# A change to a kernel

A Trainium2 kernel in raw Bass. Each change is traced through the code before it is run; then its result is given, and at the end why.

## The inputs

From the reference program:

~~~python
D_MODEL = 1024
BATCH = 1
SEQ = 512
DEPTH = 1
CHUNK = 64
QBLK = 128
MEM_LEN = 256
EPS = 1e-6
POOL_WIDTH = D_MODEL // 4
POOL_GROUPS = 4
POOL_GDIM = POOL_WIDTH // POOL_GROUPS
POOL_WINDOWS = (2, 4, 8, 16)
RWKV_WIDTH = D_MODEL // 4
RWKV_HEAD = 64
RWKV_HEADS = RWKV_WIDTH // RWKV_HEAD
D_DECAY_LORA = 64
D_AAA_LORA = 64
D_GATE_LORA = 128
RWKV_COLS = 3 * RWKV_WIDTH + D_DECAY_LORA + D_AAA_LORA + D_GATE_LORA
RWKV_SPLITS = tuple(int(i) for i in np.cumsum(
    [RWKV_WIDTH, RWKV_WIDTH, RWKV_WIDTH, D_DECAY_LORA, D_AAA_LORA]))
RWKV_GN_EPS = 64e-5
DIFF_WIDTH = D_MODEL // 2
DIFF_HEADS = 4
DIFF_VDIM = DIFF_WIDTH // DIFF_HEADS
DIFF_QK = DIFF_VDIM // 2
DIFF_COLS = 3 * DIFF_WIDTH
P_IN = POOL_WIDTH + RWKV_COLS + DIFF_COLS
XA_HEADS = 4
XA_HEAD = D_MODEL // XA_HEADS
D_FF = 2816
CONV_W = 3
F32 = jnp.float32
SGU_CHUNK = 128
SGU_GROUPS = 4
SGU_GROUP_DIM = 128
SGU_WIDTH = SGU_GROUPS * SGU_GROUP_DIM
N_HEADS = 8
HEAD_DIM = 64
IDX_HEADS = 8
IDX_DIM = 64
def setup_inputs(seed=0):
    out = dict(first_inputs(seed))
    for name, value in second_inputs(seed + 1).items():
        if name != "x":
            out[name + "_2"] = value
    for name, value in third_inputs(seed + 2).items():
        if name != "x":
            out[name + "_3"] = value
    return out
def setup_inputs(seed=0):
    import zlib
    import numpy as np
    out = dict(_drawn_inputs(seed))
    spreads = {}
    factors = {'xa_norm_g': 4.752, 'mem_norm_g': 3.297, 'xa_q_norm': 3.771, 'xa_k_norm': 4.059}
    for name, (base, spread) in spreads.items():
        noise = np.random.default_rng([zlib.crc32(name.encode()), seed]).standard_normal(out[name].shape)
        drawn = base * np.exp(spread * noise) if base else spread * noise
        out[name] = __import__('jax').numpy.asarray(drawn.astype(out[name].dtype))
    for name, factor in factors.items():
        out[name] = (out[name] * factor).astype(out[name].dtype)
    return out
~~~

## The kernel

This version passes the check below. Parts that the changes do not touch are left out, as marked.

~~~python
from contextlib import ExitStack, contextmanager
import math
import numpy as np
import concourse.bass as bass
from concourse import mybir
F32 = mybir.dt.float32
F32R = mybir.dt.float32r
ALU = mybir.AluOpType
ACT = mybir.ActivationFunctionType
AX = mybir.AxisListType.X
P = 128
D = 1024
KT = D // P
S = 512
# ... lines 15 to 22 left out
HD = 64
C3 = 88
NC3 = T3 // C3
# ... lines 26 to 32 left out
TOPK = 128
NEG = -1.0e30
# ... lines 35 to 58 left out
    ident = np.eye(P)
# ... lines 60 to 94 left out
    causal = np.where(i[None, :] <= i[:, None], 0.0, NEG)
    causal88 = np.zeros((P, 2 * C3))
    causal88[:C3, :C3] = np.where(np.arange(C3)[None, :] <= np.arange(C3)[:, None], 0.0, NEG)
    parts = {"c_square": sq, "c_levels_r": lr, "c_levels_g": lg, "c_recip_count": recip_count,
             "c_chunk_keep": chunk_keep, "c_gdn_keep": gdn_keep, "c_dist": dist, "c_cos": cos, "c_sin": sin,
             "c_causal": causal, "c_causal88": causal88}
# ... lines 101 to 135 left out
        at = slice(j * D // of, (j + 1) * D // of)
# ... lines 137 to 143 left out
        at = slice(j * D // of, (j + 1) * D // of)
# ... lines 145 to 148 left out
    def lo_upto(self, eng, n):
        while self.lo_next <= min(n, self.total - 1):
            self.split_lo(eng, self.lo_next)
            self.lo_next += 1
# ... lines 153 to 169 left out
    def __init__(self, K, ctx, steps, rows, shape, norm=None, parts=ROW_PARTS, at=None, split=0):
        self.parts, self.split = parts, split
        self.norm, self.tiles = norm, shape[0] if len(shape) > 1 else 1
        self.nc, self.slabs, self.rows, self.steps, self.n0 = K.nc, K.slabs, rows, steps, K.slabs.n
# ... lines 174 to 217 left out
    def ahead_lo(self, dve, steps):
        for i in steps:
            self.slabs.lo_upto(dve, self.n0 + min(i + 2, self.steps))
            if i + self.parts < self.steps:
                self._rows_lo(dve, i + self.parts)
# ... lines 223 to 232 left out
def warm(K, bank, count, cols=512):
    for _ in range(count):
        K.nc.tensor.matmul(K.ps[:, bank, 0:cols], K.ident, K.sq[:, 0:cols], start=True, stop=True)
class Chain:
    def __init__(self, eng, sem):
        self.eng, self.sem, self.n = eng, sem, 0
# ... lines 239 to 242 left out
class Core:
    def __init__(self, nc, ctx, stream, total):
        self.nc, self.ctx = nc, ctx
        self.ps = ctx.enter_context(nc.psum_tensor("ps", [P, 8, 512], F32))
        self.slabs = Slabs(nc, ctx, stream, total)
# ... lines 248 to 251 left out
        self.xn = ctx.enter_context(nc.sbuf_tensor("xn", [P, KT, T3], F32))
        self.eps = ctx.enter_context(nc.sbuf_tensor("eps", [P, 7], F32))
        self.ident, self.ones, self.blk, self.rot, self.upper = (self.sq[:, n * P:(n + 1) * P] for n in range(5))
# ... lines 255 to 259 left out
        self.count, self.in_use, self.cleared = 0, [], []
    def sem(self, name):
        self.count += 1
        self.in_use.append(self.nc.alloc_semaphore(name=f"{name}_{self.count}"))
        return self.in_use[-1]
# ... lines 265 to 272 left out
        self.cleared, self.in_use = self.in_use, []
# ... lines 274 to 279 left out
    def pick(self, h, n, rows=8):
        return self.ident[0:rows, h:h + 1].to_broadcast((rows, n))
    def buf(self, ctx, name, shape, dtype=F32):
        self.count += 1
        return ctx.enter_context(self.nc.sbuf_tensor(f"{name}_{self.count}", shape, dtype))
    def next_at(self):
        return -(-self.nc.sbuf_base // WORD) * WORD
    def over(self, name, shape, at):
        return self.nc.alloc_sbuf_tensor_at(name, shape, F32R, offset=at)
    def at(self, name, shape, at):
        return self.nc.alloc_sbuf_tensor_at(name, shape, F32, offset=at)
# ... lines 291 to 293 left out
        both = ctx.enter_context(self.nc.sbuf_tensor(f"{name}_{self.count}", [P, skipped // 4 + 2 * words], F32R))
        return [both[:, skipped // 4 + n * words:skipped // 4 + (n + 1) * words] for n in range(2)]
    def moving(self, ctx, name, shape, pitch=0, at=OPERAND_AT):
# ... lines 297 to 299 left out
    rows = space[:, 0:math.prod(shape[:-1]) * pitch].rearrange("p (r n) -> p r n", n=pitch)[:, :, 0:shape[-1]]
# ... lines 301 to 328 left out
    def __init__(self, K, ctx, src, dst, gain, cols, arrived=None):
        self.arrived = arrived
        self.K, self.src, self.dst, self.gain, (self.lo, self.hi) = K, src, dst, gain, cols
# ... lines 332 to 340 left out
        K, nc = self.K, self.K.nc
# ... lines 342 to 346 left out
        for rows, a, b in self.lots:
            nc.scalar.activation(self.rstd[0:rows, a:b], K.ps[0:rows, 3 + a:3 + b, 0], ACT.Sqrt, bias=K.eps_col[0:rows, :], scale=1.0 / D).then_inc(self.rooted, 1)
    def tensor(self, pe):
        K, nc = self.K, self.K.nc
# ... lines 351 to 360 left out
        K, nc = self.K, self.K.nc
# ... lines 362 to 377 left out
def norm_stage(K, src, dst, gain, cols, transfers=None):
# ... lines 379 to 396 left out
def residual_norm(K, ctx, gain, cols, arrived=None):
    return Norm(K, ctx, lambda k: K.h[:, k, :], lambda k: K.xn[:, k, :], gain, cols, arrived)
class Group:
    def __init__(self, feed, banks, first, steps, filled, filled_before=0, joint=False):
        self.feed, self.banks, self.first, self.steps, self.filled, self.joint = feed, banks, first, steps, filled, joint
        self.before = filled_before
# ... lines 403 to 435 left out
    def __init__(self, K, ctx, gain, n, scale=None, known=False, arrived=None, src=None, like=None, apart=False, at=OPERAND_AT):
        self.K, self.n, self.arrived, self.bias = K, n, arrived, K.eps_col
# ... lines 438 to 455 left out
        K = self.K
        self.gain, self.split, self.known, self.before = gain, split, known, None
# ... lines 458 to 461 left out
        self.split, self.before = True, before
# ... lines 463 to 472 left out
        self.K.nc.vector.scalar_tensor_tensor(out=self.lo[:, k], in0=self.shaped(self.src(k)), scalar=self.K.vec(self.gain, k),
                                              in1=self.hi[:, k].bitcast(F32), op0=ALU.mult, op1=ALU.subtract).then_inc(self.lo_ready, 1)
# ... lines 475 to 486 left out
        K = self.K
# ... lines 488 to 492 left out
        K = self.K
        act.wait_ge(self.summed, 1)
        for rows, a, b in self.lots:
# ... lines 496 to 498 left out
        for rows, a, b in self.lots:
            self.K.nc.vector.reciprocal(self.rstd[0:rows, a:b], self.rstd[0:rows, a:b]).then_inc(self.inverted, 1)
    def spreads(self, pe):
        K = self.K
# ... lines 503 to 508 left out
        K = self.K
# ... lines 510 to 515 left out
        self.h, self.gains, self.bias = K.h, gains, K.eps_squared
# ... lines 517 to 521 left out
        self.K.nc.vector.scalar_tensor_tensor(out=self.lo[:, k, META:T3], in0=self.h[:, k, 0:S], scalar=self.gains.both[:, k:k + 1],
                                              in1=self.hi[:, k, META:T3].bitcast(F32), op0=ALU.mult, op1=ALU.subtract).then_inc(self.lo_ready, 1)
# ... lines 524 to 549 left out
        self.K, self.ins, self.meta = K, ins, K.xn[:, :, 0:META]
        self.both, self.weight = (K.buf(ctx, f"carried_{n}", [P, KT]) for n in ("gains", "weight"))
# ... lines 552 to 554 left out
        K, nc = self.K, self.K.nc
# ... lines 556 to 565 left out
        self.K, self.h, self.to, self.rows, self.factor = K, K.h, K.xn, rows, factor
# ... lines 567 to 616 left out
    def __init__(self, K, rows, name, tiles, banks, behind=0, early=False, first=0):
        self.K, self.nc, self.slabs, self.rows, self.tiles, self.count = K, K.nc, K.slabs, rows, tiles, tiles + behind
        self.n = rows.n
        self.n0 = K.slabs.n
        K.slabs.n += self.count
        self.halves = [(0, self.n)] if self.n <= 512 else [(0, self.n // 2), (self.n // 2, self.n)]
        self.cut, self.first = banks, first
# ... lines 624 to 638 left out
    def product(self, pe, i, at=None, beside=None):
        slabs, rows, n = self.slabs, self.rows, self.n0 + i
        at = self.tile(i) if at is None else at
# ... lines 642 to 678 left out
        rows, slabs = self.rows, self.slabs
# ... lines 680 to 700 left out
        rows, slabs = self.rows, self.slabs
# ... lines 702 to 718 left out
    def ahead_lo(self, dve, i):
        self.slabs.lo_upto(dve, self.n0 + min(i + 3, self.count + 1))
class Ffn(Columns):
    def __init__(self, K, ctx, name, rows, ups, downs, parts=None):
# ... lines 723 to 732 left out
    def ahead_lo(self, dve, i):
        self.slabs.lo_upto(dve, self.n0 + min(i + 3, self.count))
    def tensor(self, pe):
        slabs, rows, nc = self.slabs, self.rows, self.nc
# ... lines 737 to 781 left out
    def add_residual(self, dve, cols, then=None):
# ... lines 783 to 808 left out
        self.K, self.then = K, then
# ... lines 810 to 820 left out
        feed, then = self.feed, self.then
# ... lines 822 to 832 left out
        K, feed, then = self.K, self.feed, self.then
# ... lines 834 to 843 left out
        self.K, self.minus_lambda, self.ins = K, minus_lambda, ins
# ... lines 845 to 867 left out
        self.K, self.u, self.y, self.ins, self.w = K, pool_u, y, ins, w
# ... lines 869 to 872 left out
        self.arrived, self.chain = K.sem("pool_arrived"), K.sem("pool_chain")
# ... lines 874 to 899 left out
        K = self.K
# ... lines 901 to 903 left out
        K = self.K
# ... lines 905 to 908 left out
def front_1_stage(K, y, pool_u, z, V, diff_qk, diff_v, dist, minus_lambda, pooled, ins):
    nc = K.nc
    POOL, QK, DV, TILES = 8, 10, 18, 22
# ... lines 912 to 924 left out
        rows = Rows(K, local, "mix_norm_g", S, arrived=K.x_arrived)
        cols = Columns(K, rows, "mix1", TILES, 6)
# ... lines 927 to 1177 left out
        self.K, self.nc, self.groups, self.sets = K, K.nc, groups, sets
# ... lines 1179 to 1182 left out
        at = flat[g * SQUARE:(g + 1) * SQUARE, n * self.per * self.unit + g * SQUARE:]
# ... lines 1184 to 1189 left out
        nc, rows = self.nc, self.groups * SQUARE
# ... lines 1191 to 1210 left out
        nc, rows = self.nc, self.groups * SQUARE
# ... lines 1212 to 1222 left out
def rwkv_chunk_stage(K, V, tok, out, ins):
    nc = K.nc
    (_, a_t, b_t, k_t, r_t, _, _) = V
    (a_tok, v_tok) = tok
    (x1, x2, rbk) = out
    rb, rk = rbk[0:CH], rbk[CH:P]
    PAIRS, LOTS = 2, 4
# ... lines 1230 to 1241 left out
        arrived, zeroed, b_zeroed, a_zeroed, unit_set, chain, a_ready, b_ready, r_ready, placed, ak_masked, rb_masked, w_filled, w_out, zh_filled, turned_h, zh_out, invh_out, dh_filled, low_out, low_ready, x_filled = (K.sem(f"rwkv_{n}") for n in (
            "masks_arrived", "blocks_zeroed", "b_zeroed", "A_zeroed", "unit_set", "chunk_chain", "a_blocks_ready", "b_blocks_ready", "r_blocks_ready",
            "inverses_placed", "ak_masked", "rb_masked", "w_filled", "w_out", "zh_filled", "turned_h", "zh_out", "invh_out", "dh_filled", "low_out", "low_ready", "x_filled"))
# ... lines 1245 to 1500 left out
def rwkv_scan_stage(K, V, tok, mats, y, memory):
# ... lines 1502 to 1505 left out
    PAIRS = 2
    with ExitStack() as local:
# ... lines 1508 to 1512 left out
        u_filled, u_ready, s_filled, s_ready, y_filled, y_out, chain, cleared = (K.sem(n) for n in (
# ... lines 1514 to 1667 left out
def head_norm_stage(K, groups, beside, jobs, tile_rows, tile_count):
# ... lines 1669 to 1679 left out
    with ExitStack() as local:
# ... lines 1681 to 1700 left out
        def take(e, n):
            src, place, t0, k = lots[n]
# ... lines 1703 to 1711 left out
        with K.stage() as block:
            @block.tensor
            def _(pe):
# ... lines 1715 to 1734 left out
                def spreads(n):
# ... lines 1736 to 1741 left out
                    for i, (a, b) in enumerate(token_tiles(n)):
                        if heads == 1:
                            value = rstd[0:b - a, n, i:i + 1].to_broadcast((b - a, P))
                        else:
                            value = pair[0:b - a, n % 2, i].rearrange("p h r -> p (h r)")
# ... lines 1747 to 1761 left out
            def _(act):
                for at in range(0, firsts[G], 2):
                    nc.scalar.activation(square[:, at, 0:sources[at].shape[-1]], sources[at], ACT.Square).then_inc(squared, 1)
                def roots(n):
                    _, _, width, times = groups[n]
                    act.wait_ge(summed, n + 1)
                    for rows, a, b in shares(n):
                        nc.scalar.activation(rstd[0:rows, n, a:b], sums_at(n, rows, a, b), ACT.Sqrt, bias=K.eps_times[times][0:rows, :], scale=times / width).then_inc(rooted, 1)
# ... lines 1770 to 1789 left out
            def _(dve):
# ... lines 1791 to 1808 left out
                for n in range(G + 2):
                    if n < G:
                        inverses(n)
                    if n >= 2:
                        applications(n - 2)
# ... lines 1814 to 1820 stand in the diff
    kmax = units[0][2]
    value_rows = value_rows or rows
    flat = K.ps[:].rearrange("p b n -> p (b n)")
    dts = (width + P - 1) // P
    drows = P if paired else min(width, P)
# ... lines 1826 to 1832 left out
    with ExitStack() as local:
        p = K.buf(local, "probs", [P, KEEP, parts, kmax * rows])
        s = K.buf(local, "scores", [P, 2, parts, kmax * rows]) if bias else None
# ... lines 1836 to 1841 stand in the diff
            lo = (u % 2) * 1024 + part * 512
            return flat[0:rows, lo:lo + n]
        def stream(sp):
            if woven:
                woven.sync(sp)
# ... lines 1847 to 1849 left out
        with K.stage() as block:
# ... lines 1851 to 1854 left out
            def _(pe):
                def score(u):
                    keys = units[u][2] * rows
                    if u >= 2:
                        pe.wait_ge(exped if bias is None else maxed, parts * (u - 1))
# ... lines 1860 to 1889 left out
                def values(u):
# ... lines 1891 to 1894 left out
                    for d in range(dts):
                        for t in range(kt):
                            last = nc.tensor.matmul(K.ps[0:drows, 6 + u % 2, d * rows:(d + 1) * rows], value(h, t, d), pT[0:value_rows, u % depth, t, :], start=t == 0, stop=t == kt - 1)
# ... lines 1898 to 1903 stand in the diff
                        woven.tensor(pe, n)
            @block.vector
            def _(dve):
                link = Chain(dve, chain)
                def maxima(u):
                    keys = units[u][2] * rows
# ... lines 1910 to 1949 left out
            def _(act):
# ... lines 1951 to 1959 left out
                def turned_out(u):
                    kt = units[u][2]
                    act.wait_ge(turned, u + 1)
                    if u >= depth:
                        act.wait_ge(o_filled, (u - depth) // 2 + 1 if paired else u - 1)
# ... lines 1965 to 1968 left out
                def out_pair(u):
                    m = u // 2
                    if u % 2:
                        act.wait_ge(o_filled, m + 1)
                        nc.scalar.activation(place(units[u], 0), K.ps[0:P, 6 + m % 2, 0:rows], ACT.Copy).then_inc(o_out, 1)
                def out(u):
                    act.wait_ge(o_filled, u + 1)
# ... lines 1976 to 1981 stand in the diff
                    turn(n, EXP, exps)
                    turn(n, TURN_OUT, turned_out)
                    turn(n, OUT, out_pair if paired else out)
                    if woven:
                        woven.scalar(act, n)
            @block.gpsimd
# ... lines 1988 to 1993 stand in the diff
                    pp = p[0:rows, u % KEEP]
                    inv = stat[0:rows, u % KEEP, 0, 3:4]
                    if parts == 1:
                        nc.gpsimd.tensor_scalar(pp[:, 0, 0:keys], pp[:, 0, 0:keys], inv, None, ALU.mult).then_inc(p_ready, 1)
                    else:
                        nc.gpsimd.tensor_scalar(factors[0:rows, u % KEEP, :], K.ident[0:rows, 0:rows], inv, None, ALU.mult).then_inc(spread, 1)
def mixer_1(K, y, ins):
    nc = K.nc
    with ExitStack() as mix:
        z = K.buf(mix, "rwkv_z", [P, 8, 1 + S])
        with ExitStack() as rec:
# ... lines 2005 to 2008 left out
            with ExitStack() as early:
# ... lines 2010 to 2012 left out
                minus_lambda = K.buf(early, "minus_lambda", [P, 1])
# ... lines 2014 to 2016 left out
                with ExitStack() as att:
                    biases = K.buf(att, "diff_bias", [P, 4, S])
                    units = [(h, i, i + 1) for h in range(4) for i in range(4)]
# ... lines 2020 to 2022 left out
                    def scores(unit, part, lo, hi, to):
# ... lines 2024 to 2026 left out
                    attention_stage(K, units, P, scores, lambda h, t, d: diff_v[:, t, h * P:(h + 1) * P],
                                    lambda unit, d: y[:, 4 + unit[0], unit[1] * P:(unit[1] + 1) * P],
                                    bias=lambda unit: biases[:, unit[0], (3 - unit[1]) * P:4 * P],
# ... lines 2030 to 2049 left out
def cross_front_stage(K, rows, q, k, y):
    nc = K.nc
    TILES = KT
    LANES = {2: [("k", 0)], 3: [("k", 1)], 4: [("q", 0)], 5: [("q", 1), ("k", 2)], 6: [("q", 2), ("k", 3)], 7: [("q", 3)]}
    line = [lane for i in sorted(LANES) for lane in LANES[i]]
    place = {lane: n for n, lane in enumerate(line)}
    with ExitStack() as local:
# ... lines 2057 to 2063 left out
        def width(lane):
# ... lines 2065 to 2067 left out
        with K.stage() as block:
# ... lines 2069 to 2096 left out
            def _(act):
# ... lines 2098 to 2104 left out
                def square_root(lane):
# ... lines 2106 to 2110 left out
                    nc.scalar.activation(root[:, n % 2, 0:width(lane)], K.ps[:, 6 + n % 2, 0:width(lane)], ACT.Sqrt,
                                         bias=K.eps_times[times], scale=times / (4 * HD)).then_inc(rooted, 1)
# ... lines 2113 to 2147 left out
def cross_attention(K, rows, o, k, v, ins):
    nc = K.nc
    with ExitStack() as xa:
        q = K.buf(xa, "xa_q", [P, KT, S])
        cross_front_stage(K, rows, q, k, o)
        def scores(unit, part, lo, hi, to):
# ... lines 2154 to 2160 left out
def conv_ffn_1(K, rows, y, then):
    nc = K.nc
    with ExitStack() as local:
# ... lines 2164 to 2170 left out
        conv, gelu, chain, multiplied = (K.sem(n) for n in ("conv_done", "gelu_done", "conv_chain", "ffn_multiplied"))
# ... lines 2172 to 2284 left out
def front_2_stage(K, sgu, rows, u, vg, q, v, k, k_odd, qi, ki, wi, scores, spare, ins):
# ... lines 2286 to 2300 left out
    place = {lane: n for n, lane in enumerate(line)}
    table, part, relu = spare[:, 0:2, :], spare[:, 2:4, :], spare[:, 4:6, :]
    wide_w = spare[:, 6, :]
    with ExitStack() as local:
        cols = Columns(K, rows, "front2", SLABS, 6)
        causal = K.buf(local, "causal", [P, P])
# ... lines 2307 to 2505 left out
def gates_select_stage(K, rows, gate, scores, mask, spare, ins):
    nc = K.nc
    TILES, ROUNDS, SHORT = 16, TOPK // 8, 6
    above, equal, work = spare[:, 0, :], spare[:, 1, :], spare[:, 2, :]
    with ExitStack() as local:
        cols = Columns(K, rows, "gates2", TILES, 8)
        causal = K.buf(local, "causal", [P, P])
# ... lines 2513 to 2516 left out
        arrived, chain = K.sem("causal_arrived"), K.sem("select_chain")
        with K.stage() as block:
            @block.sync
            def _(sp):
                sp.dma_start(causal[:], ins["c_causal"]).then_inc(arrived, 16)
                cols.sync(sp)
            @block.tensor
            def _(pe):
                for i in range(TILES):
                    if i >= cols.turns:
                        pe.wait_ge(drained, i - cols.turns + 1)
                    cols.product(pe, i)
            @block.gpsimd
# ... lines 2530 to 2536 stand in the diff
                for i in range(TILES):
                    cols.ahead_hi(act, i)
# ... lines 2539 to 2570 left out
class WovenMerge:
    BANKS, FIRST, SLABS, KS = (1, 3), 4, 4, 4
    def __init__(self, K, room, x, gate, merged):
        self.K, self.x, self.gate, self.merged = K, x, gate, merged
        self.n0 = K.slabs.n
        K.slabs.n += self.SLABS
        self.hi, self.lo = room.hi[:, 0:self.KS], room.lo[:, 0:self.KS]
        self.hi_ready, self.lo_ready, self.filled, self.drained = (
# ... lines 2579 to 2584 stand in the diff
        if not 0 <= m < KT:
            return
        slab, odd = self.n0 + m // 2, m % 2
# ... lines 2588 to 2612 left out
    def vector(self, dve, n):
        if n < self.KS:
            dve.wait_ge(self.hi_ready, n + 1)
            self.K.nc.vector.tensor_tensor(self.lo[:, n], self.x[:, n, :], self.hi[:, n].bitcast(F32), ALU.subtract).then_inc(self.lo_ready, 1)
# ... lines 2617 to 2661 left out
class Network2:
    TILES = FF2 // P
# ... lines 2664 to 2710 left out
    def gpsimd(self, pool):
        self.ffn.rows.add(pool)
def block_2_mixer(K, rows, y, ins):
    with ExitStack() as mix:
# ... lines 2715 to 2720 left out
        with ExitStack() as att:
            mask = K.buf(att, "dsa_mask", [P, 4, S])
            with ExitStack() as front:
                vg = K.buf(front, "sgu_v", [P, 4, S])
                ki = K.buf(front, "index_k", [P, 2, S])
                scores = {i: K.buf(front, "index_score", [P, (i + 1) * P]) for i in range(1, 4)}
# ... lines 2727 to 2734 left out
            attention_stage(K, [(h, i, i + 1) for h in range(8) for i in range(4)], P, part_scores,
                            lambda h, t, d: v[:, t, h * HD:(h + 1) * HD],
                            lambda unit, d: yb[:, unit[0] // 2, unit[1] * P:(unit[1] + 1) * P],
                            bias=lambda unit: mask[:, unit[1], 0:unit[2] * P], paired=True, depth=3,
                            woven=WovenMerge(K, rows, u, gate, lambda m: K.xn[:, m, 0:S]))
        merge_stage(K, yb, gate, lambda m: K.xn[:, m, 0:S])
FOX_HEADS = 8
GDN_HEADS = 8
QUAD = 4
# ... lines 2744 to 2801 left out
def mix_in_3_stage(K, network, fq, fk, fv, gin, wide_heads, causal, scale, factor, ins):
    nc = K.nc
    TILES, GDN, FV, FQ, FK = 25, 1, 13, 17, 21
# ... lines 2805 to 2808 left out
    with ExitStack() as local:
# ... lines 2810 to 2817 left out
        cleared = K.sem("heads_cleared")
# ... lines 2819 to 3021 left out
def gate_3_stage(K, rows, yf, yg, gates, merge_rows):
    nc = K.nc
    Z, TILES = 4, 20
# ... lines 3025 to 3115 left out
def gdn_rates_stage(K, wide_heads, q, q0, tok, last_decay, k_wide, zeroed, keys, values, rooms, ins):
    nc = K.nc
    heads = wide_heads[0:8]
    k_tok = k_wide[0:C3]
# ... lines 3120 to 3122 left out
    with ExitStack() as local:
        turned, turned_out, spread, chain, q_filled, q_out, last_in, picked, cleared, tiles_turned, tiles_out = (K.sem(n) for n in (
# ... lines 3125 to 3132 left out
        with K.stage() as block:
# ... lines 3134 to 3167 left out
            def _(dve):
                link = Chain(dve, chain)
                nc.vector.tensor_copy(last_sum[:], wide_heads[:, 2, :].rearrange("h (c i) -> h c i", i=C3)[:, :, C3 - 1]).then_inc(last_in, 1)
# ... lines 3171 to 3176 left out
                nc.vector.tensor_tensor(tok[:, 3], sums, tok[:, 1], ALU.subtract).then_inc(turned_out, 1)
                for n in range(SPREADS):
                    i, (lo, hi) = n // 2, HALVES[n % 2]
                    dve.wait_ge(q_filled, n + 1)
                    nc.vector.tensor_tensor(q0[:, i, lo:hi], K.ps[:, 2 + n % 2, 0:hi - lo], q[:, i, lo:hi], ALU.mult).then_inc(q_out, 1)
            @block.scalar
            def _(act):
                heads_of = pair[:].rearrange("p i (o x) -> p (i o) x", x=HD)
                nc.scalar.activation(heads_of, K.ident[:, 0:8].unsqueeze(2).to_broadcast((P, 8, HD)), ACT.Copy).then_inc(picked, 1)
                def take(n):
                    _, to, _, count, key = lots[n]
                    act.wait_ge(tiles_turned, n + 1)
                    if key:
                        act.wait_ge(cleared, 1)
# ... lines 3191 to 3200 left out
            def _(pool):
                nc.gpsimd.memset(k_wide[HD:P], 0.0).then_inc(cleared, 1)
# ... lines 3203 to 3206 left out
                nc.gpsimd.memset(rooms.amat[0:HD, UNITS * C3:], 0.0).then_inc(starts_cleared, 1)
                pool.wait_ge(starts_cleared, 2)
                nc.gpsimd.memset(rooms.inverse[:], 0.0).then_inc(starts_cleared, 1)
# ... lines 3210 to 3212 left out
class GateRows:
# ... lines 3214 to 3225 left out
    def split_lo(self, k):
        return self.K.nc.vector.scalar_tensor_tensor(out=self.lo[k], in0=self.src(k), scalar=self.K.vec(self.gain, k),
                                                     in1=self.hi[k].bitcast(F32), op0=ALU.mult, op1=ALU.subtract)
LOTS = 2 * NC3
# ... lines 3230 to 3239 stand in the diff
        self.rhs = [K.at(f"gdn_beta_{name}", [P, 2, QUAD, HD], rows_at + 3 * wide + n * rhs) for n, name in enumerate(("v", "k"))]
        self.invT = K.at("gdn_invT", [P, UNITS * C3 + 8], inputs_at)
# ... lines 3242 to 3248 stand in the diff
    (amask, prod, inv), (bv, bk) = rooms.wides, rooms.rhs
    SH = [C3, QUAD, C3]
    SIDES = (slice(0, UNITS), slice(HD, HD + UNITS))
    TURNED = HD + UNITS
    PLACES = 2
    with ExitStack() as local:
        chain = K.sem("gdn_chain")
        (sums_filled, keys_filled, queries_filled, subtracted, absolute, exped, weighted, a_ready, attn_ready, attn_masked, inverse_cleared, taken, lower_in, lower_cleared,
         turning_cleared, solved, turning_in, turned_back, placed_dve, placed_act) = (K.sem(f"gdn_{n}") for n in (
# ... lines 3258 to 3268 left out
        def units(t, n, rows=slice(0, C3)):
# ... lines 3270 to 3304 left out
        with K.stage() as block:
            @block.tensor
            def _(pe):
# ... lines 3308 to 3374 left out
                pe.wait_ge(a_ready, LOTS)
                for g in range(GROUPS):
                    pe.wait_ge(attn_ready, LOTS if g == GROUPS - 1 else LOTS - 2)
                    rows = slice(g * SQUARE, (g + 1) * SQUARE)
                    for c in range(BASE):
                        for e in range(2):
                            last = nc.tensor.transpose(taken_bank(g, e)[:, c, :], columns(g, e, c), K.ident[rows, rows])
                    last.then_inc(taken, 1)
                warm(K, 7, 11)
                pe.wait_ge(turning_in, 2)
                for j in range(BASE):
                    b, r = divmod(j, 4)
# ... lines 3387 to 3392 stand in the diff
                link = Chain(dve, chain)
                def weigh(n):
                    dve.wait_ge(weighted, n + 1)
                    dve.wait_ge(keys_filled, n + 1)
                    at = units(amat, n)
                    nc.vector.scalar_tensor_tensor(out=at, in0=keys_bank(n), scalar=-1.0, in1=at, op0=ALU.mult, op1=ALU.mult).then_inc(a_ready, 1)
                    dve.wait_ge(queries_filled, n + 1)
                    nc.vector.tensor_tensor(own(attnT, n), queries_bank(n), own(attnT, n), ALU.mult).then_inc(attn_ready, 1)
                nc.vector.memset(lower[:], 0.0).then_inc(lower_cleared, 1)
                def subtract(n):
                    dve.wait_ge(sums_filled, n + 1)
# ... lines 3404 to 3413 stand in the diff
                    nc.vector.tensor_copy(lower[SIDES[1], g], taken_bank(g, 1)[:, :, BASE:SQUARE]).then_inc(lower_in, 1)
                dve.wait_ge(lower_in, 2 * GROUPS)
# ... lines 3416 to 3426 left out
                nc.vector.tensor_copy(turning[SIDES[1], :, :, 1, :].rearrange("p r g s -> p g s r"), inverse[SIDES[1]]).then_inc(turning_in, 1)
# ... lines 3428 to 3433 left out
                def step(n, l, second):
                    if second:
                        r, m = n % SPREAD, n // SPREAD
                        dve.wait_ge(d_filled[r], 3 * m + l + 1)
                        if l == TOP:
                            dve.wait_ge(placed_act, 3 if n >= LOTS // 2 else 2)
                            dve.wait_ge(placed_dve, 3)
                        lo = UP[l] if l else 0
                        at = units(invT, n, slice(0, UP[l]))[:, :, lo:lo + WIDTH[l]]
                        nc.vector.tensor_tensor(at, bank(2 * r, UP[l], WIDTH[l]), at, ALU.add).then_inc(d_added[r], 1)
                def result(n):
                    pass
                run(step, result)
            @block.scalar
            def _(act):
                for n in range(LOTS):
                    act.wait_ge(subtracted, n + 1)
                    nc.scalar.activation(own(attnT, n), own(attnT, n), ACT.Abs).then_inc(absolute, 1)
                    act.wait_ge(absolute, n + 1)
                    nc.scalar.activation(own(attnT, n), own(attnT, n), ACT.Exp, scale=-1.0).then_inc(exped, 1)
# ... lines 3454 to 3457 left out
                act.wait_ge(queries_filled, LOTS)
                nc.scalar.activation(invT[:], K.ident[:, 0:1].to_broadcast((P, UNITS * C3 + 8)), ACT.Copy, scale=0.0).then_inc(inverse_cleared, 1)
                act.wait_ge(solved, 1)
                act.wait_ge(turning_cleared, 1)
                nc.scalar.activation(turning[SIDES[0], :, :, 0, :].rearrange("p r g s -> p g s r"), inverse[SIDES[0]], ACT.Copy).then_inc(turning_in, 1)
# ... lines 3463 to 3473 left out
                def result(n):
# ... lines 3475 to 3477 left out
                    nc.scalar.activation(own(value, n), K.ps[0:C3, 2 * r, 0:QUAD * HD].rearrange("p (i j) -> p i j", j=HD), ACT.Copy).then_inc(x_out[r], 1)
# ... lines 3479 to 3482 left out
            def _(pool):
                def top(n):
# ... lines 3485 to 3488 left out
                    nc.gpsimd.tensor_tensor(amask[0:C3, r], units(amat, n), masks[:, 0:1, :].to_broadcast(SH), ALU.mult).then_inc(masked[r], 1)
                nc.gpsimd.memset(turning[:], 0.0).then_inc(turning_cleared, 1)
                pool.wait_ge(turning_cleared, 1)
                for n in range(LOTS):
                    pool.wait_ge(exped, n + 1)
# ... lines 3494 to 3502 stand in the diff
                    pool.wait_ge(rhs_ready, n + 1)
                    nc.gpsimd.tensor_tensor(keys, keys, over(3, n, HD), ALU.mult)
                    if n + SPREAD < LOTS:
# ... lines 3506 to 3521 stand in the diff
            return K.ps[0:rows, b, 0:QUAD * i].rearrange("p (h i) -> p h i", i=i)
        with K.stage() as block:
            @block.tensor
            def _(pe):
                def outputs(c, pairs_of):
                    for i in range(*pairs_of):
                        to = pairs(P, 4 + c % 2, C3)[:, i, :]
                        nc.tensor.matmul(to, state[:, c % 2, i, :], q0[:, i, c * C3:(c + 1) * C3], start=True, stop=False)
                        for o in range(2):
# ... lines 3531 to 3538 stand in the diff
                        pe.wait_ge(s_ready, 2 * c)
                    for i in range(QUAD):
                        last = nc.tensor.matmul(pairs(C3, c % 2, P)[:, i, :], kcdT[:, c, i, :], s[:, i, :], start=True, stop=True)
                    last.then_inc(v_filled, 1)
                    if c:
                        outputs(c - 1, (QUAD // 2, QUAD))
                    pe.wait_ge(v_ready, c + 1)
                    for i in range(QUAD):
                        last = nc.tensor.matmul(pairs(P, 2 + c % 2, P)[:, i, :], k_tail[:, c, i * P:(i + 1) * P],
                                                vn[:, c % 2, 2 * i:2 * i + 2, :].rearrange("p o v -> p (o v)"), start=True, stop=True)
                    last.then_inc(s_filled, 1)
                    if c >= 2:
                        pe.wait_ge(y_out, c - 1)
                    outputs(c, (0, QUAD // 2))
                outputs(NC3 - 1, (QUAD // 2, QUAD))
# ... lines 3554 to 3562 stand in the diff
                        dve.wait_ge(y_filled, c - 1)
                    grid = K.ps[0:C3, c % 2, 0:H * HD].rearrange("p (h i) -> p h i", i=HD)
                    nc.vector.scalar_tensor_tensor(out=vn[0:C3, c % 2], in0=grid, scalar=-1.0, in1=value[:, c], op0=ALU.mult, op1=ALU.add).then_inc(v_ready, 1)
                    for o in range(2):
                        link(nc.vector.tensor_tensor(kept[half[o]], state[half[o], c % 2, :, half[o]], last_decay[half[o], :, c:c + 1].to_broadcast((HD, QUAD, HD)), ALU.mult))
                    dve.wait_ge(s_filled, c + 1)
                    if c:
                        dve.wait_ge(y_filled, c)
                    for o in range(2):
                        nc.vector.tensor_tensor(state[half[o], (c + 1) % 2, :, half[o]], pairs(P, 2 + c % 2, P)[half[o], :, half[o]], kept[half[o]], ALU.add).then_inc(s_ready, 1)
# ... lines 3573 to 3575 left out
                    dve.wait_ge(s_ready, 2 * (c + 1))
            @block.scalar
            def _(act):
                for c in range(NC3):
                    for k in range(KT * c // NC3, KT * (c + 1) // NC3):
                        gate_rows.split_hi(k).then_inc(hi_ready, 1)
                    act.wait_ge(y_filled, c + 1)
                    nc.scalar.activation(y[:, :, c * C3:(c + 1) * C3], pairs(P, 4 + c % 2, C3), ACT.Copy).then_inc(y_out, 1)
# ... lines 3584 to 3703 left out
    def gpsimd(self, pool):
        nc = self.K.nc
        for m in range(1, KT - 2):
            pool.wait_ge(self.squared, m + 1)
            if m > 1:
                pool.wait_ge(self.added, m - 1)
            nc.gpsimd.tensor_tensor(self.total, self.square[:, 0] if m == 1 else self.total, self.square[:, m], ALU.add).then_inc(self.added, 1)
        pool.wait_ge(self.kept, 1)
        pool.wait_ge(self.gained_ready, KT)
        for m in self.OTHERS:
            nc.gpsimd.tensor_tensor(self.gained(m), self.gained(m), self.scale, ALU.mult).then_inc(self.normed_too, 1)
# ... lines 3715 to 3744 left out
def conv_ffn_3(K, rows, out):
    nc = K.nc
    with ExitStack() as local:
# ... lines 3748 to 3754 left out
        conv, silu, chain, multiplied = (K.sem(n) for n in ("conv3_done", "silu_done", "conv3_chain", "ffn3_multiplied"))
# ... lines 3756 to 3811 left out
def block_3(K, ins, out):
    with ExitStack() as mix:
# ... lines 3814 to 3818 left out
        wide_heads = K.buf(mix, "head_rates", [P, 4, T3])
# ... lines 3820 to 3822 left out
        gin = K.buf(mix, "gdn_in", [P, 12, 3 + T3])
        yg = gin[:, 0:4, 3:3 + T3]
        gate_lo_at = K.next_at()
        K.buf(mix, "gate_rows_room", [P, T3])
        with ExitStack() as fox:
            scale = K.buf(fox, "branch3_scale", [P, T3])
            causal = K.buf(fox, "causal88", [C3, C3])
            fk = K.buf(fox, "fox_k", [P, FOX_HEADS, T3])
            fv = K.buf(fox, "fox_v", [P, NC3, 512])
            mix_in_3_stage(K, network, fq, fk, fv, gin, wide_heads, causal, scale[:], factor[:], ins)
            K.h, K.xn = normed, fq
            def scores(unit, part, lo, hi, to):
                h, i, _ = unit
                return K.nc.tensor.matmul(to, fq[:, h, i * C3:(i + 1) * C3], fk[:, h, lo:hi], start=True, stop=True)
# ... lines 3837 to 3843 stand in the diff
            last_decay = K.buf(gdn, "gdn_last_decay", [P, QUAD, NC3])
            wide_k = K.buf(gdn, "gdn_k_tok", [P, NC3, 512])
# ... lines 3846 to 3851 stand in the diff
            with ExitStack() as early:
                rooms = ChunkRooms(K, early, fq_at, gin_at, heads_at)
# ... lines 3854 to 3861 stand in the diff
        merge_3_stage(K, yf, yg, gates, merge_rows, lambda m: K.xn[:, m, :])
    with ExitStack() as span:
        rows = Rows(K, span, "norm_ffn_w_3", TAIL, src=lambda k: K.h[:, k, FROM:T3], apart=True)
# ... lines 3865 to 3929 left out
def paired(w, cols):
# ... lines 3931 to 3958 left out
~~~

## The check

Each version is built for the chip and then run in the instruction-level simulator with its race detector on. The run must end, and the outputs must be finite and agree with the reference within bounds. A version can fail by a data race, a semaphore race, a deadlock, NaN or inf, wrong values, a read of memory that it has not written, or a refusal by the build. The simulator fills memory that was never written with NaN and refuses most reads of bytes that still belong to an earlier tile.

## Change 1, to the kernel above

~~~diff
--- before.py
+++ after.py
@@ -1814,7 +1814,7 @@
                     for m in lots_at(n):
                         if m % 2:
                             take_odd(dve, m)
-def attention_stage(K, units, rows, scores, value, place, bias=None, diagonal=None, parts=1, minus_lambda=None, width=HD, value_rows=None, first=None, woven=None, paired=False, depth=2):
+def attention_stage(K, units, rows, scores, value, place, bias=None, diagonal=None, parts=1, ramp=False, minus_lambda=None, width=HD, value_rows=None, first=None, woven=None, paired=False, depth=2):
     nc = K.nc
     U = len(units)
     units = sorted(units, key=lambda unit: -unit[2])
@@ -1836,6 +1836,7 @@
         pT = K.buf(local, "probsT", [P, depth, kmax, rows])
         stat = K.buf(local, "softmax_stats", [P, KEEP, parts, 4])
         factors = K.buf(local, "softmax_factors", [P, KEEP, rows]) if parts == 2 else None
+        started = K.buf(local, "softmax_started", [P, 1])[:] if ramp else None
         padded, spread, scored, maxed, exped, inverted, p_ready, turned, pT_out, o_filled, o_out, chain = (K.sem(n) for n in (
             "att_padded", "factors_spread", "scored", "maxed", "exped", "inverted", "p_ready", "p_turned", "pT_out", "o_filled", "o_out", "att_chain"))
         def bank(u, part, n):
@@ -1898,6 +1899,8 @@
                     last.then_inc(o_filled, 1)
                 for n in range(U + VALUE):
                     turn(n, 0, score)
+                    if ramp and n == 1:
+                        warm(K, 7, 1)
                     turn(n, VALUE, value_pair if paired else values)
                     turn(n, TURN, transposes)
                     if woven:
@@ -1976,6 +1979,8 @@
                     for d in range(dts):
                         ins = nc.scalar.activation(place(units[u], d), K.ps[0:drows, 6 + u % 2, d * rows:(d + 1) * rows], ACT.Copy)
                     ins.then_inc(o_out, 1)
+                if ramp:
+                    nc.scalar.activation(started, K.ident[:, 0:1], ACT.Exp)
                 if value_rows > rows:
                     act.wait_ge(padded, 1)
                 for n in range(U + OUT):
@@ -1988,6 +1993,8 @@
             def _(pool):
                 if value_rows > rows:
                     nc.gpsimd.memset(pT[HD:value_rows], 0.0).then_inc(padded, 1)
+                if woven:
+                    woven.gpsimd(pool)
                 for u in range(U):
                     keys = units[u][2] * rows
                     pool.wait_ge(inverted, parts * u + 1)
@@ -2530,7 +2537,7 @@
             def _(pool):
                 cols.start_lo(pool)
                 for i in range(TILES):
-                    cols.ahead_lo(pool, i)
+                    K.slabs.lo_upto(pool, cols.n0 + min(i + 3, TILES))
             @block.scalar
             def _(act):
                 cols.start_hi(act)
@@ -2579,6 +2586,8 @@
             K.sem(f"merge_{n}") for n in ("rows_hi_ready", "rows_lo_ready", "tile_filled", "tile_drained"))
     def sync(self, sp):
         self.K.slabs.refill(sp, self.n0 + 1, self.SLABS)
+    def gpsimd(self, pool):
+        self.K.slabs.lo_upto(pool, self.n0 + 1)
     def tensor(self, pe, n):
         K, slabs = self.K, self.K.slabs
         m, k = divmod(n - self.FIRST, self.KS)
@@ -3230,10 +3239,12 @@
 UNITS, GROUPS, SPREAD = QUAD * LOTS, 3, 3
 class ChunkRooms:
     def __init__(self, K, ctx, rows_at, inputs_at, heads_at):
-        self.masks = K.buf(ctx, "gdn_masks", [C3, 2, C3])
+        self.values_at = K.next_at()
         self.inverse = K.buf(ctx, "gdn_inverses", [P, GROUPS, BASE, BASE])
         self.pick_at = K.next_at()
         K.buf(ctx, "gdn_pick_room", [P, QUAD * P + 8])
+        self.new_values = K.at("gdn_new_values_room", [P, 2, GDN_HEADS, HD], self.values_at)
+        self.masks = K.buf(ctx, "gdn_masks", [C3, 2, C3])
         self.amat = K.buf(ctx, "gdn_A", [P, UNITS * C3 + 8])
         wide, rhs = 4 * SPREAD * QUAD * C3, 4 * 2 * QUAD * HD
         self.wides = [K.at(f"gdn_{name}", [P, SPREAD, QUAD, C3], rows_at + n * wide) for n, name in enumerate(("A_level", "prod", "inv"))]
@@ -3242,7 +3253,7 @@
         self.turning = K.at("gdn_turning", [P, BASE, GROUPS, 2, BASE], inputs_at + 4 * 8 * (3 + T3))
         self.lower = K.at("gdn_lower", [P, GROUPS, BASE, BASE], heads_at)
         self.part = K.at("gdn_lower_part", [P, GROUPS, BASE * BASE // 4], heads_at + 4 * GROUPS * BASE * BASE)
-def gdn_chunk_stage(K, gin, wide_heads, tok, k_tok, v_tok, out, rooms):
+def gdn_chunk_stage(K, gin, wide_heads, tok, k_tok, v_tok, out, rooms, state):
     nc = K.nc
     (kcdT, value, attnT) = out
     masks, amat, invT, inverse, lower, part, turning = rooms.masks, rooms.amat, rooms.invT, rooms.inverse, rooms.lower, rooms.part, rooms.turning
@@ -3387,6 +3398,7 @@
                     last = nc.tensor.transpose(K.ps[0:GROUPS * SQUARE, 4 + b, r * P:r * P + TURNED],
                                                turning[0:TURNED, j].rearrange("p g e s -> p (g e s)"), K.ident[0:TURNED, 0:TURNED])
                 last.then_inc(turned_back, 1)
+                warm(K, 0, 2)
                 run(step, result)
             @block.vector
             def _(dve):
@@ -3404,10 +3416,12 @@
                     nc.vector.tensor_tensor(own(attnT, n), sums_bank(n), over(1, n, C3), ALU.subtract).then_inc(subtracted, 1)
                 for n in range(2):
                     subtract(n)
-                for n in range(LOTS):
-                    if n + 2 < LOTS:
-                        subtract(n + 2)
-                    weigh(n)
+                for c in range(NC3):
+                    if c < NC3 - 1:
+                        for n in (2 * c + 2, 2 * c + 3):
+                            subtract(n)
+                    for n in (2 * c, 2 * c + 1):
+                        weigh(n)
                 dve.wait_ge(lower_cleared, 1)
                 for g in range(GROUPS):
                     dve.wait_ge(taken, g + 1)
@@ -3494,9 +3508,13 @@
                     nc.gpsimd.tensor_tensor(units(amat, n), own(attnT, n), over(0, n, C3), ALU.mult).then_inc(weighted, 1)
                 for n in range(SPREAD):
                     top(n)
+                nc.gpsimd.memset(state[:], 0.0)
                 for n in range(LOTS):
                     if n >= 2:
                         pool.wait_ge(x_filled[(n - 2) % SPREAD], 2 * ((n - 2) // SPREAD) + 2)
+                    if n == 4:
+                        pool.wait_ge(turning_in, 2)
+                        nc.gpsimd.memset(rooms.new_values[HD:P], 0.0)
                     keys, values = (own(t.rearrange("p c (h i) -> p c h i", i=HD), n) for t in (k_tok, v_tok[:]))
                     nc.gpsimd.tensor_tensor(bv[0:C3, n % 2], values, over(0, n, HD), ALU.mult)
                     nc.gpsimd.tensor_tensor(bk[0:C3, n % 2], keys, over(2, n, HD), ALU.mult).then_inc(rhs_ready, 1)
@@ -3506,16 +3524,16 @@
                         top(n + SPREAD)
                     pool.wait_ge(attn_ready, n + 1)
                     nc.gpsimd.tensor_tensor(own(attnT, n), own(attnT, n), masks[:, 1:2, :].to_broadcast(SH), ALU.mult)
-def gdn_scan_stage(K, mats, k_tail, q0, last_decay, y, gate_rows):
+def gdn_scan_stage(K, mats, k_tail, q0, last_decay, y, gate_rows, state, values_at):
     nc = K.nc
     (kcdT, value, attnT) = mats
     H = GDN_HEADS
     with ExitStack() as local:
-        state = K.buf(local, "gdn_state", [P, 2, QUAD, P])
+        assert K.next_at() == values_at
+        vn = K.buf(local, "gdn_new_values", [P, 2, H, HD])
         kept = K.buf(local, "gdn_kept", [P, QUAD, HD])
-        vn = K.buf(local, "gdn_new_values", [P, 2, H, HD])
-        cleared, v_filled, v_ready, s_filled, s_ready, y_filled, y_out, chain = (K.sem(n) for n in (
-            "gdn_cleared", "gdn_v_filled", "gdn_v_ready", "gdn_s_filled", "gdn_s_ready", "gdn_y_filled", "gdn_y_out", "gdn_scan_chain"))
+        v_filled, v_ready, s_filled, s_ready, y_filled, y_out, chain = (K.sem(n) for n in (
+            "gdn_v_filled", "gdn_v_ready", "gdn_s_filled", "gdn_s_ready", "gdn_y_filled", "gdn_y_out", "gdn_scan_chain"))
         hi_ready = K.sem("gate_rows_hi_ready")
         half = [slice(o * HD, (o + 1) * HD) for o in range(2)]
         def pairs(rows, b, i):
@@ -3531,8 +3549,6 @@
                             last = nc.tensor.matmul(to[half[o]], vn[:, c % 2, 2 * i + o, :], attnT[:, c, 2 * i + o, :], start=False, stop=True)
                     if pairs_of[1] == QUAD:
                         last.then_inc(y_filled, 1)
-                warm(K, 6, 2)
-                pe.wait_ge(cleared, 2)
                 for c in range(NC3):
                     s = state[:, c % 2]
                     if c:
@@ -3554,9 +3570,6 @@
             @block.vector
             def _(dve):
                 link = Chain(dve, chain)
-                nc.vector.memset(state[:], 0.0).then_inc(cleared, 1)
-                nc.vector.memset(vn[HD:P], 0.0).then_inc(cleared, 1)
-                dve.wait_ge(cleared, 2)
                 for c in range(NC3):
                     dve.wait_ge(v_filled, c + 1)
                     if c >= 2:
@@ -3837,7 +3850,7 @@
             attention_stage(K, [(h, i, i + 1) for h in range(FOX_HEADS) for i in range(NC3)], C3, scores,
                             lambda h, t, d: fv[:, t, h * HD:(h + 1) * HD],
                             lambda unit, d: yf[:, unit[0] // 2, unit[1] * C3:(unit[1] + 1) * C3],
-                            diagonal=causal[:], value_rows=P, paired=True, depth=4)
+                            diagonal=causal[:], value_rows=P, ramp=True, paired=True, depth=4)
         with ExitStack() as gdn:
             q0 = K.buf(gdn, "gdn_q0", [P, 4, T3])
             tok = K.buf(gdn, "gdn_tok_rates", [C3, 4, NC3, 8])
@@ -3846,6 +3859,7 @@
             k_tok, v_tok = wide_k[0:C3], K.buf(gdn, "gdn_v_tok", [C3, NC3, 512])
             kcdT = K.buf(gdn, "gdn_kcdT", [P, NC3, QUAD, C3])
             attnT = K.buf(gdn, "gdn_attnT", [P, NC3, GDN_HEADS, C3])
+            state = K.buf(gdn, "gdn_state", [P, 2, QUAD, P])
             value = v_tok[:].rearrange("p c (h i) -> p c h i", i=HD)
             lo_at = [gin_at + 4 * 8 * (3 + T3) + 4 * T3 * t for t in range(4)] + [heads_at + 4 * T3 * t for t in (0, 1, 3)] + [gate_lo_at]
             rows = GateRows(K, fq_at, lo_at, factor[:, FROM:T3], "norm_mix_w_3")
@@ -3854,8 +3868,8 @@
                 gdn_rates_stage(K, wide_heads, gin[:, 0:4, 3:3 + T3], q0, tok, last_decay, wide_k, (attnT,),
                                 gin[:, 4:8, 3:3 + T3], (gin[:, 8:12, 3:3 + T3], v_tok), rooms, ins)
                 mats = (kcdT, value, attnT)
-                gdn_chunk_stage(K, gin, wide_heads, tok, k_tok, v_tok, mats, rooms)
-            gdn_scan_stage(K, mats, wide_k, q0, last_decay, yg, rows)
+                gdn_chunk_stage(K, gin, wide_heads, tok, k_tok, v_tok, mats, rooms, state)
+            gdn_scan_stage(K, mats, wide_k, q0, last_decay, yg, rows, state, rooms.values_at)
         gates = K.buf(mix, "branch3_gates", [P, 16, T3])
         merge_rows = K.moving(mix, "rows", [ROW_PARTS, 2, 2, TAIL // 2], HALF)
         gate_3_stage(K, rows, yf, yg, gates, merge_rows)
~~~

### Trace

1. The hunks in order.
- `attention_stage` gains `ramp`, a `[P, 1]` buffer `started`, `warm(K, 7, 1)` on TensorE at `n == 1`, one `Exp` into `started`, and `woven.gpsimd(pool)`.
- `gates_select_stage`: the `lo_upto` bound becomes `min(i + 3, TILES)`.
- `WovenMerge.gpsimd`: `lo_upto(pool, self.n0 + 1)`.
- `ChunkRooms`: `values_at` is taken before `inverse`; `new_values` is an alias there; `masks` moves behind the pick room.
- `gdn_chunk_stage`: takes `state`; `warm(K, 0, 2)` after `turned_back`; regrouped `subtract`/`weigh`; GpSimd memsets of `state` and `new_values[HD:P]`.
- `gdn_scan_stage`: `state` passed in, `vn` allocated first under an assert; `cleared`, both memsets, their waits and `warm(K, 6, 2)` go.
- `block_3`: `ramp=True`, `state` allocated in `gdn`.

2. `warm(K, 7, 1)` writes `K.ps[:, 7, 0:512]`. With `paired=True`, `out_pair` reads `K.ps[0:P, 6 + m % 2, 0:rows]`, so bank 7 is first used by pair m = 1 (units 2 and 3). The warm-up is issued at n = 1, ahead of `value_pair` on TensorE. The Trainium skill, page "PSUM — Partial Sum Buffer", states that matmuls start and complete in program order, so pair 1's matmuls overwrite afterwards. ScalarE reads bank 7 only after `act.wait_ge(o_filled, m + 1)` with value 2. Scores use `lo = (u % 2) * 1024 + part * 512`, banks 0 to 3. The transpose banks are in lines left out. With `kmax * rows` = 6 × 88 = 528 columns, above one bank, and banks 6 and 7 taken by values, the printed lines put nothing else in bank 7.

3. `activation(started, K.ident[:, 0:1], ACT.Exp)` reads a constant, gives e or 1, and nobody reads `started`. It carries no increment; the stage end orders it against reuse of those four bytes, and `K.stage` is left out. The next ScalarE instruction writes `p`, not `started`.

4. Slab bounds. `cols.count` = 16 + 0. The old bound was `n0 + min(i + 3, 17)`: i = 0 gives n0+3, i = 13 gives n0+16, i = 14 and 15 give n0+17. The new bound tops out at n0+16. `K.slabs.n` after `cols` is n0+16, which is `WovenMerge.n0`. So slab n0+17 is no longer split in the gates stage, and `lo_upto(pool, self.n0 + 1)` splits exactly that one: `lo_next` = n0+17 ≤ n0+17, one trip. The count of splits is unchanged.

5. Can that split block GpSimd in the attention stage? It stands before `pool.wait_ge(inverted, ...)`. Its waits are inside `split_lo`, left out. The old code completed the same split one stage earlier, so whatever it waits for was met before this stage starts, unless it came later than the end of the gates stage, which would have hung the passing version. No cycle follows. Its consumer, `slab = self.n0 + m // 2`, reaches this slab at m = 2; the wait on the slab's readiness is in lines left out.

6. The regrouped loop. LOTS = 2 × NC3. Old order: s0 s1, s2 w0, s3 w1, s4 w2. New order: s0 s1, s2 s3 w0 w1, s4 s5 w2 w3; at c = NC3−1 only the last two `weigh` calls. Every index is covered once. Question: does `subtract(2c+3)` wait on something needing `weigh(2c)`? It waits `sums_filled ≥ 2c+4`, from TensorE lines 3308 to 3374, left out. If TensorE waited on `a_ready` for lot 2c before filling sums 2c+3, it would hang; the printed lines show no such wait. `weighted` depends on `exped`, which depends on `subtracted`, all earlier in the new order.

7. The alias `new_values`: 2 × 8 × 64 × 4 = 4096 bytes from `values_at`. The pick room alone is (512 + 8) × 4 = 2080 bytes; `inverse` is 3 × BASE² × 4. With three groups of SQUARE rows and `BASE:SQUARE` halves, BASE = 16 fits SQUARE = 32 (96 ≥ 88 rows), giving 3072 bytes; BASE's definition is left out. Then 3072 + 2080 = 5152 ≥ 4096, so the alias ends inside the pick room and misses `masks`, which GpSimd still reads.

8. The memset writes partitions 64 to 127 over `inverse` and the first 1024 bytes of the pick room. Readers of `inverse` after the solve: VectorE copies `inverse[SIDES[1]]` (partitions from 64) with `turning_in`, ScalarE copies `inverse[SIDES[0]]` with `turning_in`. `pool.wait_ge(turning_in, 2)` needs both, and both follow the solve's writes. That closes the hazard on `inverse`. Users of the pick room are left out. At n = 4 GpSimd has also waited `x_filled[2] ≥ 2`, which comes from `run`, after `pe.wait_ge(turning_in, 2)`, so the new wait cannot hang and TensorE's earlier sums and key products have completed.

9. Who writes `vn[HD:P]` under its own name? The scan writes `vn[0:C3, c % 2]`, partitions 0 to 87. TensorE reads `vn[:, c % 2, ...]`, all 128 partitions, at c = 0 in the `k_tail` matmul. The removed `memset(vn[HD:P], 0.0)` was the only write to partitions 88 to 127 under `gdn_new_values`. Now these bytes are written under `gdn_new_values_room`, a fixed-address tensor, while `early` is open, and `vn` is a fresh `sbuf_tensor` allocated after `early` closes. The values there are zeros. The check refuses reads of bytes still belonging to an earlier tile, so this read is exposed. Against that, the kernel already reaches bytes through `K.at` and `K.over` aliases, but whether any passes data from an alias into a later `K.buf` is not printed. The Trainium skill does not say how ownership is tracked.

10. The assert: `values_at` is `next_at()` at the start of `early`; after `early` closes the base returns, and `vn` is the first allocation in `local`. This holds if nothing is allocated in between; `K.buf` alignment against `WORD` is unseen.

11. `state`: zeroed by GpSimd without an increment, under the same name the scan reads, one stage earlier. Its bytes lie in `gdn`, not shared with chunk-stage buffers. The removed `pe.wait_ge(cleared, 2)` and `dve.wait_ge(cleared, 2)` are replaced by the stage boundary; the final `attnT` multiply, also without increment, crosses the same boundary and later GpSimd increments (`rhs_ready`) follow both memsets. Space grows by 4096 bytes during the chunk stage; the total cannot be formed.

12. `warm(K, 0, 2)` writes bank 0 after `pe.wait_ge(a_ready, LOTS)` and `turning_in ≥ 2`. VectorE's `turning_in` increment follows its `lower_in` wait, so reads of `taken_bank` are complete, and the loop's last wait `attn_ready ≥ LOTS` covers the query banks. The turned transposes sit in banks 4 + b. `run` later writes bank 0 in matmul order.

13. Weighing. No deadlock or race follows from printed lines; steps 6 and 11 carry residual risk through unseen lines. The one access that the printed code leaves exposed on every schedule is step 9: TensorE reads `vn` partitions 88 to 127, never written under that name, last written under an earlier tensor. The forecast is a refusal of that read, with a pass as the alternative should ownership follow the address.

Verdict before the run: it reads memory that it has not written, or goes out of bounds (chance of passing: 42 in 100).

### Result

The version failed with a data race.

~~~text
RaceCondition: Serialization hazard (Pool instruction with Q7 core 4 writing SBUF partitions 64-79 then Pool instruction with Q7 core 0 writing SBUF partitions 64-79): the earlier instruction is Pool instruction #386 and engine Pool is only synchronized with Pool instructions through #383 when the current instruction issues; two Q7 cores both reading, or both writing, the same 16 SBUF partitions at the same time can corrupt data and hang the Pool engine (seen on trn2 hardware). Make the Pool engine wait for the earlier instruction's completion before it issues the current one.
Earlier instruction:
I-20450 :  PL TensorTensor wait:S[gdn_attn_ready_533]>=4 out=[dt.float32@gdn_attnT_505_set+792:[[4224, 88], [176, 4], [1, 88]]] in=[dt.float32@gdn_attnT_505_set+792:[[4224, 88], [176, 4], [1, 88]], dt.float32@gdn_masks_509_set+88:[[176, 88], [0, 4], [1, 88]]] op=AluOpType.mult 
Current instruction:
I-20453 :  PL Memset wait:S[gdn_turning_in_541]>=2 out=[dt.float32@gdn_new_values_room_18635_set+65536:[[1024, 64], [1, 1024]]] mode=Const constant=0 
~~~

## Why change 1 failed

Another version passed the same check. Against the failing version:

~~~diff
--- before.py
+++ after.py
@@ -3456,7 +3456,9 @@
                         at = units(invT, n, slice(0, UP[l]))[:, :, lo:lo + WIDTH[l]]
                         nc.vector.tensor_tensor(at, bank(2 * r, UP[l], WIDTH[l]), at, ALU.add).then_inc(d_added[r], 1)
                 def result(n):
-                    pass
+                    if n == 3:
+                        dve.wait_ge(turning_in, 2)
+                        nc.vector.memset(rooms.new_values[HD:P], 0.0)
                 run(step, result)
             @block.scalar
             def _(act):
@@ -3512,9 +3514,6 @@
                 for n in range(LOTS):
                     if n >= 2:
                         pool.wait_ge(x_filled[(n - 2) % SPREAD], 2 * ((n - 2) // SPREAD) + 2)
-                    if n == 4:
-                        pool.wait_ge(turning_in, 2)
-                        nc.gpsimd.memset(rooms.new_values[HD:P], 0.0)
                     keys, values = (own(t.rearrange("p c (h i) -> p c h i", i=HD), n) for t in (k_tok, v_tok[:]))
                     nc.gpsimd.tensor_tensor(bv[0:C3, n % 2], values, over(0, n, HD), ALU.mult)
                     nc.gpsimd.tensor_tensor(bk[0:C3, n % 2], keys, over(2, n, HD), ALU.mult).then_inc(rhs_ready, 1)
@@ -3524,13 +3523,14 @@
                         top(n + SPREAD)
                     pool.wait_ge(attn_ready, n + 1)
                     nc.gpsimd.tensor_tensor(own(attnT, n), own(attnT, n), masks[:, 1:2, :].to_broadcast(SH), ALU.mult)
-def gdn_scan_stage(K, mats, k_tail, q0, last_decay, y, gate_rows, state, values_at):
+def gdn_scan_stage(K, mats, k_tail, q0, last_decay, y, gate_rows, state, rooms):
     nc = K.nc
     (kcdT, value, attnT) = mats
     H = GDN_HEADS
     with ExitStack() as local:
-        assert K.next_at() == values_at
-        vn = K.buf(local, "gdn_new_values", [P, 2, H, HD])
+        assert K.next_at() == rooms.values_at
+        K.buf(local, "gdn_new_values", [P, 2, H, HD])
+        vn = rooms.new_values
         kept = K.buf(local, "gdn_kept", [P, QUAD, HD])
         v_filled, v_ready, s_filled, s_ready, y_filled, y_out, chain = (K.sem(n) for n in (
             "gdn_v_filled", "gdn_v_ready", "gdn_s_filled", "gdn_s_ready", "gdn_y_filled", "gdn_y_out", "gdn_scan_chain"))
@@ -3869,7 +3869,7 @@
                                 gin[:, 4:8, 3:3 + T3], (gin[:, 8:12, 3:3 + T3], v_tok), rooms, ins)
                 mats = (kcdT, value, attnT)
                 gdn_chunk_stage(K, gin, wide_heads, tok, k_tok, v_tok, mats, rooms, state)
-            gdn_scan_stage(K, mats, wide_k, q0, last_decay, yg, rows, state, rooms.values_at)
+            gdn_scan_stage(K, mats, wide_k, q0, last_decay, yg, rows, state, rooms)
         gates = K.buf(mix, "branch3_gates", [P, 16, T3])
         merge_rows = K.moving(mix, "rows", [ROW_PARTS, 2, 2, TAIL // 2], HALF)
         gate_3_stage(K, rows, yf, yg, gates, merge_rows)
~~~

The cause is `nc.gpsimd.memset(rooms.new_values[HD:P], 0.0)` at `n == 4`. The deciding rule comes from the message: two Q7 cores must not write the same 16 partitions at once, even in different tensors.

I-20450 is the `attnT` mask multiply of lot 3 (`attn_ready>=4`; offset 792 = 704 + 88). It covers partitions 0-87, core 4 writes 64-79, and it carries no increment. I-20453 starts at partition 64 (65536 / 1024), and the message gives 64-79 to core 0. The waits between them, `x_filled` and `turning_in`, count other engines. GpSimd last waited on itself at `rhs_ready` ≥ 4, likely #383; the `keys` multiply, `top(6)` and the `attnT` multiply then give #386.

That multiply also stands in the passing kernel, where its printed neighbours all start at partition 0.

Hunks 1 and 2 move the memset to VectorE behind `dve.wait_ge(turning_in, 2)`, which removes the pair and does not merely hide it.

The Trainium skill, page "GPSIMD Engine Reference", says consecutive Pool instructions are no barrier between cores. The message says that such a pair can corrupt data and hang the Pool engine, and it adds that this was seen on trn2 hardware.

The trace in hindsight. Step 8 visited the memset but tested only its bytes: "That closes the hazard on `inverse`." It never looked at the GpSimd neighbours, assuming that instructions of one engine on different tensors need no wait. The printed loop ends each trip with an `attnT` multiply over partitions 0-87 without `then_inc`, and the memset starts at `HD`. The passing code gave a hint: `memset(k_wide[HD:P], 0.0)` opens its block, and `pool.wait_ge(turning_cleared, 1)` makes GpSimd wait on itself.

Step 13, "No deadlock or race follows from printed lines", is false. So is its claim that step 9 is the one access that the printed code leaves exposed. It also ranked a scan-stage fault first, though the chunk stage runs earlier.

Step 9's suspected fault, `vn` partitions 88-127 zeroed under another name, was never reached (not run). The passing version does not have it: hunk 3 sets `vn = rooms.new_values`. The counts in steps 4, 8 and 9 hold on recount.

To carry over. When a GpSimd instruction whose operand starts at a partition other than 0 is added among GpSimd instructions that start at 0 and overlap its partitions, both reading or both writing, check that GpSimd has a wait for its own completion or an explicit drain between them, even where the tensors differ. Waits on other engines count only if they follow from that completion.
